# A change to a kernel

A Trainium2 kernel in raw Bass. Each change is traced through the code before it is run; then its result is given, and at the end why.

## The inputs

From the reference program:

~~~python
D_MODEL = 1024
BATCH = 1
SEQ = 512
DEPTH = 2
N_A_LAYERS = DEPTH // 2
N_B_LAYERS = DEPTH - N_A_LAYERS
HEAD_DIM = 64
SB_HEADS = D_MODEL // HEAD_DIM
NSA_HEADS = D_MODEL // HEAD_DIM
NSA_KV_GROUPS = 4
NSA_HPG = NSA_HEADS // NSA_KV_GROUPS
CMP_LEN = 32
CMP_STRIDE = 16
CMP_HIDDEN = 256
SEL_LEN = 64
SEL_TOPK = 16
WINDOW = 512
D_FF = 4 * D_MODEL
ROPE_THETA = 500000.0
ROT_DIM = HEAD_DIM // 4
Q_BLOCK = 128
NORM_EPS = 1e-5
NEG = -1e30
FORCED_SCORE = 1e6
DEPTH_2 = 1
MIX_WIDTH = D_MODEL
SWA_Q_HEADS = 8
SWA_KV_HEADS = 2
SWA_GROUP = SWA_Q_HEADS // SWA_KV_HEADS
WINDOW_2 = 128
BLOCK = 128
DIFF_HEADS = 4
DIFF_VDIM = 2 * HEAD_DIM
SWA_Q_COLS = SWA_Q_HEADS * HEAD_DIM
SWA_KV_COLS = SWA_KV_HEADS * HEAD_DIM
DIFF_QK_COLS = DIFF_HEADS * 2 * HEAD_DIM
DIFF_V_COLS = DIFF_HEADS * DIFF_VDIM
IN_COLS = SWA_Q_COLS + 2 * SWA_KV_COLS + 2 * DIFF_QK_COLS + DIFF_V_COLS
SWA_OUT = SWA_Q_HEADS * HEAD_DIM
DIFF_OUT = DIFF_HEADS * DIFF_VDIM
MEM_LEN = 256
CROSS_HEADS = 4
def setup_inputs(seed=0):
    out = dict(first_inputs(seed))
    for name, value in second_inputs(seed + 1).items():
        if name != "x":
            out[name + "_2"] = value
    return out
def setup_inputs(seed=0):
    import zlib
    import numpy as np
    out = dict(_drawn_inputs(seed))
    spreads = {}
    factors = {'kv_norm': 8.0,
     'nsa_gate_b': 4.53,
     'g_mix_2': 4.641,
     'sinks_2': 8.0,
     'lambda_q1_2': 6.379,
     'lambda_k1_2': 4.569,
     'lambda_k2_2': 4.039,
     'g_diff_2': 5.433,
     'g_cross_2': 8.0,
     'g_mem_2': 8.0,
     'g_mlp_2': 10.011,
     'g_final_2': 8.33}
    for name, (base, spread) in spreads.items():
        noise = np.random.default_rng([zlib.crc32(name.encode()), seed]).standard_normal(out[name].shape)
        drawn = base * np.exp(spread * noise) if base else spread * noise
        out[name] = __import__('jax').numpy.asarray(drawn.astype(out[name].dtype))
    for name, factor in factors.items():
        out[name] = (out[name] * factor).astype(out[name].dtype)
    return out
~~~

## The kernel

This version passes the check below. Parts that the changes do not touch are left out, as marked.

~~~python
import concourse.bass as bass
from concourse import mybir
from concourse.alu_op_type import AluOpType as ALU
from contextlib import ExitStack
import numpy as np
F32 = mybir.dt.float32
F32R = mybir.dt.float32r
I32 = mybir.dt.int32
ACT = mybir.ActivationFunctionType
AXL = mybir.AxisListType
P = 128
S = 512
D = 1024
KT = D // P
QT = S // P
MEM = 256
HD = 64
BLK = 256
CH = 4
NCMP = 31
NCP = 32
EPS = 1e-5
NEG = -1e30
BIG = 3e38
# ... lines 25 to 40 left out
QOFF = {3: 0, 2: 512, 0: 896, 1: 1024}
KOFF = {0: 0, 1: 512, 3: 896, 2: 1024}
CW = 1280
def build_program(nc, dram, out, upto=None):
    b = FIRST
    last_block = NBLK if upto is None else upto
    with ExitStack() as ctx:
        base = [(nc.sbuf_base + 63) // 64 * 64]
        def place(name, shape, dt=F32, at=None):
            size = 4 * int(np.prod(shape[1:]))
            size = (size + 31) // 32 * 32
            if at is None:
                at = base[0]
                base[0] += size
            return nc.alloc_sbuf_tensor_at(name, shape, dt, offset=at)
        def sem(name):
            return ctx.enter_context(nc.semaphore(name))
        KB = 1024
        x = place("x_res", [P, KT, S])
        HOFF = base[0]
# ... lines 61 to 67 left out
        AOFF = base[0]
        base[0] += 48 * KB
        NOFF = base[0]
        nrm = place("nrm", [P, 2, S])
        rstd = place("rstd", [P, S])
        XOFF = base[0]
        v_slc = place("v_slc", [P, QT, 256])
        v_win = place("v_win", [P, QT, 256])
# ... lines 76 to 88 stand in the diff
        sinT = place("sinT", [P, S])
        gain = place("gain", [P, len(GAINS), KT])
        gate_b = place("gate_b", [P, 48])
        sinks = place("sinks", [P, 8])
        nsink = place("nsink", [P, 8])
        cpos = place("cpos", [P, 2, 16])
        w2c = place("w2c", [P, 2, 2, HD])
        anyv = place("anyv", [P, 4])
# ... lines 97 to 100 left out
        stat_max, stat_nm, stat_sum, stat_rc, stat_fac, stat_sink = (small[:, :, k, :] for k in range(6))
# ... lines 102 to 120 left out
        q_rot = place("q_rot", [P, KT, S], at=AOFF + 16 * KB)
        probs = place("probs", [P, 2, CW], at=HOFF)
        probsT = place("probsT", [P, 2, CW], at=HOFF + 10 * KB)
        nq_rot = place("nq_rot", [P, 2, S], at=HOFF + 20 * KB)
        nq_plain = place("nq_plain", [P, 2, S], at=HOFF + 24 * KB)
        nk_slc = place("nk_slc", [P, S], at=HOFF + 28 * KB)
        nk_win = place("nk_win", [P, S], at=HOFF + 30 * KB)
        nv_slc = place("nv_slc", [P, QT, HD], at=NOFF)
# ... lines 129 to 136 stand in the diff
        va = place("va", [P, QT, P], at=AOFF + 26 * KB)
        vd = place("vd", [P, QT, 512], at=AOFF + 28 * KB)
        ka_dup = place("ka_dup", [P, 2, S], at=AOFF + 36 * KB)
        od = place("od", [P, 4, S], at=AOFF + 40 * KB)
        aq_s = place("aq_s", [P, 2, S], at=HOFF + 20 * KB)
        ak_s = place("ak_s", [P, S], at=HOFF + 24 * KB)
        av_s = place("av_s", [P, QT, HD], at=NOFF)
        dq_s = place("dq_s", [P, S], at=HOFF + 26 * KB)
# ... lines 145 to 153 left out
        ps = ctx.enter_context(nc.psum_tensor("ps", [P, 8, S], F32))
        flat = ps[:, :, :].rearrange("p a b -> p (a b)")
        sc = flat[:, 0:3 * S]
        pt = flat[:, 3 * S:6 * S]
# ... lines 158 to 162 left out
        out_stored, shifted, dup_k, dup_a = sem("out_stored"), sem("shifted"), sem("dup_k"), sem("dup_a")
        sq_ready, sq_used, std_ready, rstd_ready = sem("sq_ready"), sem("sq_used"), sem("std_ready"), sem("rstd_ready")
        y_ready, hhi_ready, h_ready, xn_ready = sem("y_ready"), sem("hhi_ready"), sem("h_ready"), sem("xn_ready")
        relu_ready, hid_y, hid_hi, hid_ready = sem("relu_ready"), sem("hid_y"), sem("hid_hi"), sem("hid_ready")
        (b_qk, b_v, z_done, zs_ready, nabs_ready, e_ready, l_ready, sp_ready, cum_done, arg_ready, a_ready, bpv_done,
         bhi_done, blo_done) = (sem("b_" + n) for n in ("qk", "v", "z", "zs", "nabs", "e", "l", "sp", "cum", "arg", "a",
                                                       "pv", "hi", "lo"))
        (st_qk, st_v, s_done, mx_ready, nm_ready, p_ready, esink_ready, den_ready, rc_ready, fac_ready, pn_ready, t_done,
         pt_copied, pv_done, ohi_done, olo_done) = (sem("s_" + n) for n in (
             "qk", "v", "s", "mx", "nm", "p", "esink", "den", "rc", "fac", "pn", "t", "ptc", "pv", "ohi", "olo"))
        b_added, b_hi, b_split, half_ready, cgel, cexp, ccmp, ccmp_done = (sem("c_" + n) for n in (
            "add", "bhi", "bsplit", "half", "gel", "exp", "cmp", "done"))
        rope_mm, rope_a, rope_b, rope_ready = sem("rope_mm"), sem("rope_a"), sem("rope_b"), sem("rope_ready")
        gsum, gexp, g_ready, lam_s, lam_e, consts_ready = sem("gsum"), sem("gexp"), sem("g_ready"), sem("lam_s"), sem("lam_e"), sem("consts_ready")
        trig_v, trig_a = sem("trig_v"), sem("trig_a")
        dsq, dsum, dstd, drstd, dy, dhi, dlo = (sem("d_" + n) for n in ("sq", "sum", "std", "rstd", "y", "hi", "lo"))
        def wait(eng, s, value):
            if not isinstance(value, int) or value > 0:
# ... lines 181 to 186 stand in the diff
        for i, (name, src, n, at, mode) in enumerate([
                ("mix0", x, S, 0, "split"), ("mlp0", x, S, b["mlp0"], "split"), ("kv", x, S, b["kv"], "split"),
                ("mix1", x, S, b["q"], "split"), ("mlp1", x, S, b["mlp1"], "split"), ("final1", x, S, b["in"], "place"),
                ("mix2", x, S, b["in"], "split"), ("mem", mem, MEM, b["ckv"], "split"), ("cross", x, S, b["cq"], "split"),
                ("mlp2", x, S, b["mlp2"], "split"), ("final2", x, S, NBLK, "place")]):
            NORMS[name] = dict(i=i, s=splits, pl=places, src=src, n=n, at=at, mode=mode, g=GAINS.index(name))
            splits += mode == "split"
            places += mode == "place"
        def tensor_norm(pe, name):
            k = NORMS[name]
            wait(pe, std_ready, k["i"])
            wait(pe, tile_free, 4 + 2 * k["at"])
# ... lines 199 to 211 left out
            wait(act, tile_free, 4 + 2 * k["at"])
# ... lines 213 to 221 left out
                wait(act, tile_done, 2 * k["at"])
# ... lines 223 to 277 left out
        def tensor_block_T(pe, blk, par, r_hi, r_lo, n, ready=None, tiles=(0, 1)):
# ... lines 279 to 288 left out
        def tensor_block_N(pe, blk, par, plan):
            pe.wait_ge(split_ready, blk + 1)
            for j, parts in plan:
                pe.wait_ge(tile_free, 2 * blk + j + 1)
                for tt, c0, cn, at in parts:
                    for k in range(KT):
                        mm = three(pe, ps[:, 2 * par + j, at:at + cn], h_hi[:, k, tt * P:tt * P + P],
# ... lines 296 to 302 left out
        def tensor_linear_T(pe, first, n, r_hi, r_lo, tokens=S, ready=None):
# ... lines 304 to 309 left out
        def vector_linear(dve, first, n, evacuate):
            def step(i, u):
                next_split(dve, "vector", first, i, u)
                for j in (0, 1):
                    dve.wait_ge(tile_done, 2 * (first + 2 * i + u) + j + 1)
                    evacuate(i, u, j, 2 * ((first + u) % 2) + j).then_inc(tile_free, 1)
# ... lines 316 to 364 left out
        def vector_mlp(dve, m):
            first = b["mlp%d" % m]
            def body(c):
                for q in range(8):
# ... lines 369 to 371 left out
                    for j in (0, 1):
                        bank = ps[:, 2 * ((first + q) % 2) + j, :]
                        dve.wait_ge(tile_done, 2 * blk + j + 1)
                        if q >= 4:
                            t = 2 * (q - 4) + j
                            dve.tensor_tensor(x[:, t, :], bank, x[:, t, :], ALU.add).then_inc(tile_free, 1)
# ... lines 378 to 381 left out
                        wait(dve, hid_ready, n)
                        dve.scalar_tensor_tensor(out=hid_buf[:, 0, :], in0=bank, scalar=0.0, in1=relu_buf[:, t % 2, :],
                                                 op0=ALU.max, op1=ALU.mult).then_inc(tile_free, 1)
                        dve.wait_ge(tile_free, 2 * blk + j + 5)
                        dve.wait_ge(hid_hi, n + 1)
                        dve.tensor_tensor(o_lo[:, t, :], hid_buf[:, 0, :], f32(o_hi[:, t, :]), ALU.subtract).then_inc(hid_ready, 1)
            chunk_steps(dve, first, body)
        relu_buf = place("relu_buf", [P, 2, S], at=NOFF)
        hid_buf = place("hid_buf", [P, 1, S], at=NOFF + 4 * KB)
# ... lines 391 to 412 stand in the diff
            def z(it, u):
                n = 2 * it + u
                r = slice(HD * u, HD * u + HD)
                pe.wait_ge(b_qk, it + 1)
                wait(pe, zs_ready, n)
                for j in range(QT):
                    mm = pe.matmul(sc[:, KOFF[j]:KOFF[j] + S - P * j], sb_ks[r, P * j:P * j + P], sb_qs[r, P * j:S],
                                   start=True, stop=True)
                mm.then_inc(z_done, 1)
            def cum(it, u):
                n = 2 * it + u
                pe.wait_ge(sp_ready, n + 1)
                wait(pe, arg_ready, n)
                for j in range(QT):
                    for i in range(j, QT):
                        mm = pe.matmul(pt[:, KOFF[j] + P * (i - j):KOFF[j] + S - P * j], upper[:, :] if i == j else ones[:, :],
                                       spl[:, KOFF[i]:KOFF[i] + S - P * i], start=(i == j), stop=(i == QT - 1))
                mm.then_inc(cum_done, 1)
            def pv(it, u):
                n = 2 * it + u
                pe.wait_ge(a_ready, n + 1)
                pe.wait_ge(b_v, it + 1)
                wait(pe, blo_done, n)
                for j in range(QT):
# ... lines 437 to 443 stand in the diff
                act.wait_ge(nabs_ready, n + 1)
                act.activation(soft[:, :], soft[:, :], ACT.Exp).then_inc(e_ready, 1)
                act.wait_ge(e_ready, n + 1)
                act.activation(soft[:, :], soft[:, :], ACT.Ln, bias=1.0).then_inc(l_ready, 1)
            def weights(it, u):
                n = 2 * it + u
                act.wait_ge(arg_ready, n + 1)
                act.activation(stick[:, u, :], stick[:, u, :], ACT.Exp).then_inc(a_ready, 1)
            def high(it, u):
                n = 2 * it + u
# ... lines 454 to 465 stand in the diff
                                                   op0=ALU.mult, op1=ALU.min)
                ins.then_inc(zs_ready, 1)
                dve.wait_ge(zs_ready, n + 1)
                dve.scalar_tensor_tensor(out=soft[:, :], in0=zs[:, u, :], scalar=-1.0, in1=zs[:, u, :], op0=ALU.mult,
                                         op1=ALU.min).then_inc(nabs_ready, 1)
            def argument(it, u):
                n = 2 * it + u
                dve.wait_ge(cum_done, n + 1)
                wait(dve, bpv_done, n - 1)
                dve.tensor_tensor(stick[:, u, :], zs[:, u, :], pt[:, 0:CW], ALU.subtract).then_inc(arg_ready, 1)
            def softplus(it, u):
                n = 2 * it + u
                dve.wait_ge(l_ready, n + 1)
                wait(dve, cum_done, n)
                dve.scalar_tensor_tensor(out=spl[:, :], in0=zs[:, u, :], scalar=0.0, in1=soft[:, :], op0=ALU.max,
                                         op1=ALU.add).then_inc(sp_ready, 1)
            def low(it, u):
                n = 2 * it + u
# ... lines 484 to 502 stand in the diff
        def scores_causal(q, k):
            return [(sc[:, QOFF[t]:QOFF[t] + P * (t + 1)], q[:, P * t:P * t + P], k[:, 0:P * (t + 1)], True, True) for t in range(QT)]
        def turns_causal(par):
            return [(pt[:, KOFF[j] + P * (t - j):KOFF[j] + P * (t - j) + P], probs[:, par, QOFF[t] + P * j:QOFF[t] + P * j + P])
                    for j in range(QT) for t in range(j, QT)]
        def values_causal(o, v, par, first, last):
# ... lines 509 to 537 stand in the diff
        def swa_units():
            units = []
            for g in range(4):
                r = slice(HD * (g % 2), HD * (g % 2) + HD)
                par = g % 2
                o = ps[r, 6 + g % 2, :]
                scores, regions, turns, values = [], [], [], []
                for t in range(QT):
# ... lines 546 to 553 left out
                units.append(dict(par=par, head=g, branch=0, opens=True, closes=True, bank=6 + g % 2, rows=r, scores=scores,
                                  regions=regions, turns=turns, copy=(P, 7 * P), values=values))
            return units
        def diff_units():
            units = []
            for c in range(2):
                r = slice(HD * c, HD * c + HD)
                units.append(dict(par=c, head=0, branch=c, opens=(c == 0), closes=(c == 1), bank=6, rows=slice(0, P),
                                  scores=scores_causal(dq_s[r, :], dk_s[r, :]),
                                  regions=[(t, QOFF[t], P * (t + 1), m_causal[:, S - P * (t + 1):S]) for t in range(QT)],
                                  turns=turns_causal(c), copy=(P, CW),
                                  values=values_causal(ps[:, 6, :], lambda j: dv_s[:, j, :], c, c == 0, c == 1)))
            return units
        def cross_units():
            units = []
            for u in range(2):
                scores, values = [], []
# ... lines 571 to 574 left out
                for mt in range(2):
                    for j in range(2):
                        values.append((ps[:, 6 + mt, :], cv_s[:, j, MEM * u + P * mt:MEM * u + P * mt + P],
                                       probsT[:, u, S * j:S * j + S], j == 0, j == 1))
                units.append(dict(par=u, head=u, branch=0, opens=True, closes=True, bank=None, rows=slice(0, P), scores=scores,
                                  regions=[(t, MEM * t, MEM, None) for t in range(QT)],
                                  turns=[(pt[:, S * j + P * t:S * j + P * t + P], probs[:, u, MEM * t + P * j:MEM * t + P * j + P])
# ... lines 582 to 587 stand in the diff
                                        ("diff", 4, diff_units(), HD ** -0.5), ("cross", 2, cross_units(), MEM ** -0.5)]:
            closes = sum(u["closes"] for u in units)
            ATT[name] = dict(n0=n0, o0=o0, i0=i0, its=its, units=units, scale=scale, closes=closes)
            n0 += its * len(units)
            o0 += its * closes
            i0 += its
        def unit_no(a, it, v):
            return a["n0"] + len(a["units"]) * it + v
        def output_no(a, it, v):
            return a["o0"] + a["closes"] * it + sum(u["closes"] for u in a["units"][:v])
        def tensor_attention(pe, name):
            a = ATT[name]
            U = a["units"]
            def scores(it, v):
                if v == 0:
                    pe.wait_ge(st_qk, a["i0"] + it + 1)
                wait(pe, mx_ready, unit_no(a, it, v))
                for o, l, r, first, last in U[v]["scores"]:
                    mm = pe.matmul(o, l, r, start=first, stop=last)
                mm.then_inc(s_done, 1)
            def turn(it, v):
                pe.wait_ge(pn_ready, unit_no(a, it, v) + 1)
                wait(pe, pt_copied, unit_no(a, it, v))
                for o, i in U[v]["turns"]:
                    mm = pe.transpose(o, i, ident[:, :])
                mm.then_inc(t_done, 1)
            def values(it, v):
                pe.wait_ge(pt_copied, unit_no(a, it, v) + 1)
                if v == 0:
                    pe.wait_ge(st_v, a["i0"] + it + 1)
                if U[v]["opens"]:
                    back = 1 if name in ("nsa", "swa") else 0
                    wait(pe, olo_done, output_no(a, it, v) - back)
# ... lines 621 to 632 stand in the diff
                act.activation(probsT[0:rows, U[v]["par"], 0:width], pt[0:rows, 0:width], ACT.Copy).then_inc(pt_copied, 1)
# ... lines 634 to 639 stand in the diff
                    sk = sinks[:, bass.ds(h, 1)] if not isinstance(h, int) else sinks[:, h:h + 1]
                    for t in range(QT):
                        ins = act.activation(stat_sink[:, par, t:t + 1], stat_nm[:, par, t:t + 1], ACT.Exp, bias=sk)
                for t, at, w, mask in U[v]["regions"]:
                    ins = act.activation(probs[:, par, at:at + w], probs[:, par, at:at + w], ACT.Exp,
                                         bias=stat_nm[:, par, t:t + 1], accum_out=stat_sum[:, par, t:t + 1])
                ins.then_inc(p_ready, 1)
            def high(it, v):
                if not U[v]["closes"]:
                    return
                act.wait_ge(pv_done, unit_no(a, it, v) + 1)
                r = U[v]["rows"]
                if name == "nsa":
                    ins = act.activation(o_hi[r, 2 * it + U[v]["head"] // 2, :], ps[r, U[v]["bank"], :], ACT.Copy)
                elif name == "swa":
                    ins = act.activation(o_hi[r, 2 * it + U[v]["head"] // 2, :], ps[r, U[v]["bank"], :], ACT.Copy)
                elif name == "diff":
                    ins = act.activation(od[:, it, 0:S // 2], ps[:, 6, 0:S // 2], ACT.Copy)
                else:
# ... lines 659 to 665 stand in the diff
            def largest(it, v):
                n = unit_no(a, it, v)
# ... lines 668 to 673 stand in the diff
                        dve.tensor_scalar(probs[:, par, at:at + w], sc[:, at:at + w], a["scale"], None, ALU.mult)
                        ins = dve.tensor_reduce(stat_max[:, par, t:t + 1], sc[:, at:at + w], AXL.X, ALU.max)
                    else:
                        ins = dve.tensor_tensor_reduce(probs[:, par, at:at + w], sc[:, at:at + w], mask, a["scale"], -BIG,
                                                       ALU.add, ALU.max, stat_max[:, par, t:t + 1])
                ins.then_inc(mx_ready, 1)
                dve.wait_ge(mx_ready, n + 1)
                if name == "swa":
                    h = 4 * it + U[v]["head"]
                    sk = nsink[:, bass.ds(h, 1)] if not isinstance(h, int) else nsink[:, h:h + 1]
                    dve.tensor_scalar(stat_nm[:, par, :], stat_max[:, par, :], -1.0, sk, ALU.mult, ALU.min).then_inc(nm_ready, 1)
                else:
                    dve.tensor_scalar(stat_nm[:, par, :], stat_max[:, par, :], -a["scale"] if name == "cross" else -1.0, None,
                                      ALU.mult).then_inc(nm_ready, 1)
# ... lines 688 to 693 stand in the diff
                    dve.tensor_tensor(stat_sum[:, par, :], stat_sum[:, par, :], stat_sink[:, par, :], ALU.add).then_inc(den_ready, 1)
                    dve.wait_ge(den_ready, n - a["n0"] + 1)
                dve.reciprocal(stat_rc[:, par, :], total[:, par, :]).then_inc(rc_ready, 1)
# ... lines 697 to 720 stand in the diff
            def low(it, v):
                if not U[v]["closes"]:
                    return
                r = U[v]["rows"]
                dve.wait_ge(ohi_done, output_no(a, it, v) + 1)
                if name in ("nsa", "swa"):
                    t = 2 * it + U[v]["head"] // 2
                    ins = dve.tensor_tensor(o_lo[r, t, :], ps[r, U[v]["bank"], :], f32(o_hi[r, t, :]), ALU.subtract)
                elif name == "diff":
                    ins = dve.tensor_copy(od[:, it, S // 2:S], ps[:, 6, S // 2:S])
                else:
                    for mt in range(2):
# ... lines 733 to 757 stand in the diff
            pool_attention(pool, "nsa", [(tile_free, 4 + 2 * b["nsa_o"]), (rope_ready, 12), (g_ready, 1), (dup_k, 256), (ccmp_done, 2)],
# ... lines 759 to 765 stand in the diff
                           lambda k: [(av_s[:, :, :], va[:, :, span(HD * k, HD)])])
        def pool_diff(pool):
            pool_attention(pool, "diff", [],
                           lambda h: [(dq_s[:, :], inp[:, 4 + h, :]), (dk_s[:, :], inp[:, 8 + h, :])],
                           lambda h: [(dv_s[:, :, :], vd[:, :, span(P * h, P)])])
# ... lines 771 to 775 left out
        def tensor_rope(pe, name, src, rot, first):
# ... lines 777 to 779 left out
            def tile(i, u):
                wait(pe, rope_b, r0 + 2 * i + u)
                pe.matmul(ps[:, 4 + (r0 + u) % 2, :], rot[:, :], src(2 * i + u), start=True, stop=True).then_inc(rope_mm, 1)
# ... lines 783 to 798 left out
        TC = 4 * NCMP
        def tensor_compress(pe):
            for c in range(2):
                for half in range(2):
# ... lines 803 to 805 left out
                    for j in (0, 1):
                        pe.wait_ge(tile_free, 2 * blk + j + 1)
                        for k in range(KT):
                            w = slice(j * P, j * P + P)
                            r = slice((16 * c + 8 * half + k) * TC, (16 * c + 8 * half + k + 1) * TC)
                            mm = three(pe, ps[:, 2 * (blk % 2) + j, 0:TC], w_hi[:, blk % 2, k, w], w_lo[:, blk % 2, k, w],
                                       bh[:, r], bl[:, r], k == 0, k == KT - 1)
                        mm.then_inc(tile_done, 1)
            pe.wait_ge(cgel, 7)
            for rows in (slice(0, HD), slice(HD, P)):
                for m in range(2):
# ... lines 817 to 833 stand in the diff
                    pool.dma_start(e_cmp[0:HD, c, g, :], src).then_inc(shifted, 16)
                    pool.dma_start(e_cmp[HD:P, c, g, 0:S - 1], src[:, 1:S]).then_inc(shifted, 16)
            pool.wait_ge(shifted, 256)
            for c in range(2):
                wait(pool, b_split, c)
                for g in range(4):
                    e = e_cmp[:, c, g, 0:16 * 32].rearrange("p (n j l) -> p j n l", j=8, l=2)
                    for half in range(2):
                        n = slice(half, half + NCMP)
                        pool.tensor_tensor(b_raw[:, 8 * half:8 * half + 8, g, :], e[:, :, n, 0],
                                           cpos[:, c, 8 * half:8 * half + 8].unsqueeze(2).broadcast_to([P, 8, NCMP]),
                                           ALU.add).then_inc(b_added, 1)
# ... lines 846 to 861 left out
        cexpb = place("cexpb", [P, 4 * TC], at=HOFF + 4 * KB)
        def vector_compress(dve):
            raw = b_raw[:, :, :, :].rearrange("p a b c -> p (a b c)")
            for c in range(2):
                dve.wait_ge(b_hi, c + 1)
                dve.tensor_tensor(bl[:, 16 * TC * c:16 * TC * (c + 1)], raw, f32(bh[:, 16 * TC * c:16 * TC * (c + 1)]),
                                  ALU.subtract).then_inc(b_split, 1)
            for c in range(2):
                for half in range(2):
# ... lines 871 to 873 left out
                    for j in (0, 1):
                        dve.wait_ge(tile_done, 2 * blk + j + 1)
                        bank = ps[:, 2 * (blk % 2) + j, 0:TC]
                        if half == 0:
                            dve.tensor_copy(cpre[:, c, j, :], bank).then_inc(tile_free, 1)
                        else:
                            dve.wait_ge(tile_free, 4 + 2 * blk)
                            dve.tensor_tensor(cpre[:, c, j, :], bank, cpre[:, c, j, :], ALU.add).then_inc(tile_free, 1)
# ... lines 882 to 887 stand in the diff
            dve.wait_ge(cgel, 2)
            dve.tensor_tensor(cexpb[:, :], w, u, ALU.mult).then_inc(cgel, 1)
            dve.wait_ge(cgel, 3)
            dve.tensor_scalar(cexpb[:, :], cexpb[:, :], -2.0 * 0.7978845608028654, EXP_MOST, ALU.mult, ALU.min).then_inc(cgel, 1)
            dve.wait_ge(cexp, 1)
            dve.tensor_scalar(cexpb[:, :], cexpb[:, :], 1.0, None, ALU.add).then_inc(cgel, 1)
# ... lines 894 to 903 stand in the diff
                pe.matmul(ps[:, 5, :], ones[:, :], nrm[:, 0, :], start=True, stop=True).then_inc(dsum, 1)
        def scalar_dnorm(act):
            for h in range(4):
                act.wait_ge(olo_done, ATT["diff"]["o0"] + h + 1)
                wait(act, dhi, h)
                act.activation(nrm[:, 0, :], od[:, h, :], ACT.Square).then_inc(dsq, 1)
                act.wait_ge(dsum, h + 1)
                wait(act, dy, h)
                act.activation(rstd[:, :], ps[:, 5, :], ACT.Sqrt, bias=eps_c[:, 0:1], scale=1.0 / P).then_inc(dstd, 1)
                act.wait_ge(dy, h + 1)
                act.activation(o_hi[:, 4 + h, :], nrm[:, 1, :], ACT.Copy).then_inc(dhi, 1)
        def vector_dnorm(dve):
            for h in range(4):
                dve.wait_ge(dstd, h + 1)
                dve.reciprocal(rstd[:, :], rstd[:, :]).then_inc(drstd, 1)
# ... lines 919 to 993 left out
        def _(sp):
# ... lines 995 to 1007 left out
        def _(pool):
# ... lines 1009 to 1032 left out
        def _(pe):
# ... lines 1034 to 1052 left out
            tensor_block_N(pe, b["gate"], b["gate"] % 2, GATES)
# ... lines 1054 to 1057 left out
            tensor_attention(pe, "nsa")
# ... lines 1059 to 1073 left out
            tensor_attention(pe, "swa")
# ... lines 1075 to 1085 left out
            pe.wait_ge(olo_done, ATT["cross"]["o0"] + 4)
# ... lines 1087 to 1091 left out
        def _(act):
            act.dma_start(x[:, :, :], dram["xT"]).then_inc(x_landed, 16)
            for name, t in CONSTS:
                act.dma_start(full(t), dram[name]).then_inc(const_landed, 16)
            scalar_consts(act)
# ... lines 1097 to 1102 stand in the diff
            scalar_mlp(act, 0)
            if stop("kv"):
                return
            scalar_norm(act, "kv")
            scalar_linear(act, b["kv"], 6)
# ... lines 1108 to 1137 left out
        def _(dve):
# ... lines 1139 to 1264 left out
    rows = lambda a: np.ascontiguousarray(np.broadcast_to(a, (P,) + a.shape))
# ... lines 1266 to 1271 left out
        w2c=np.ascontiguousarray(i["cmp_w2"].reshape(2, 2, P, HD).transpose(2, 0, 1, 3)),
# ... lines 1273 to 1286 left out
~~~

## The check

Each version is built for the chip and then run in the instruction-level simulator with its race detector on. The run must end, and the outputs must be finite and agree with the reference within bounds. A version can fail by a data race, a semaphore race, a deadlock, NaN or inf, wrong values, a read of memory that it has not written, or a refusal by the build. The simulator fills memory that was never written with NaN and refuses most reads of bytes that still belong to an earlier tile.

## Change 1, to the kernel above

~~~diff
--- before.py
+++ after.py
@@ -76,13 +76,14 @@
         k_cmp = place("k_cmp", [P, 4, NCP])
         v_cmp = place("v_cmp", [P, 4, HD])
         gates = place("gates", [P, QT, 48])
-        m_sb = place("m_sb", [P, S])
+        pcmp = place("pcmp", [P, S])
+        m_sb = place("m_sb", [P, S], at=XOFF)
         m_causal = place("m_causal", [P, S])
         m_swa = place("m_swa", [P, 2 * P])
         m_cmp = place("m_cmp", [P, QT, NCP])
         ident = place("ident", [P, P])
         ones = place("ones", [P, P])
-        upper = place("upper", [P, P])
+        upper = place("upper", [P, P], at=XOFF + 4 * KB)
         rot1 = place("rot1", [P, P])
         rot2 = place("rot2", [P, P])
         cosT = place("cosT", [P, S])
@@ -129,8 +130,11 @@
         nv_win = place("nv_win", [P, QT, HD], at=NOFF + KB)
         nk_cmp = place("nk_cmp", [P, NCP], at=NOFF + 2 * KB)
         nv_cmp = place("nv_cmp", [P, HD], at=NOFF + 2 * KB + 256)
+        cstat = place("cstat", [P, 4, 16], at=NOFF + 2 * KB + 512)
+        cmpT = place("cmpT", [P, S], at=NOFF + 3 * KB)
         cpre = place("cpre", [P, 2, 2, 4 * NCMP], at=HOFF)
         cwork = place("cwork", [P, 2, 2, 4 * NCMP], at=HOFF + 2 * KB)
+        cval = place("cval", [P, 2, 4, 4, NCP], at=HOFF + 6 * KB)
         rope_t = place("rope_t", [P, 2, S], at=NOFF)
         rope_i = place("rope_i", [P, S], I32, at=NOFF)
         inp = place("inp", [P, 13, S], at=AOFF)
@@ -181,6 +185,7 @@
                 eng.wait_ge(s, value)
         def f32(ap):
             return ap.bitcast(F32)
+        print("left", nc.sbuf_usable_end - base[0])
         NORMS = {}
         splits = 0
         places = 0
@@ -391,22 +396,22 @@
         eps_c = place("eps_c", [P, 1])
         assert base[0] <= nc.sbuf_usable_end, (base[0], nc.sbuf_usable_end)
         def pipelined(eng, iterations, units, parts):
-            for v in range(units):
+            most = max(lag for lag, _ in parts)
+            ahead = min(iterations, -(-most // units))
+            def step(it, v):
                 for lag, part in parts:
-                    if v >= lag:
-                        part(0, v - lag)
-            if iterations > 1:
-                with eng.Fori(1, iterations) as it:
+                    back, unit = divmod(v - lag, units)
+                    if not isinstance(it, int) or 0 <= it + back < iterations:
+                        part(it + back, unit)
+            for it in range(ahead):
+                for v in range(units):
+                    step(it, v)
+            if ahead < iterations:
+                with eng.Fori(ahead, iterations) as it:
                     for v in range(units):
-                        for lag, part in parts:
-                            if v >= lag:
-                                part(it, v - lag)
-                            else:
-                                part(it - 1, v - lag + units)
-            for v in range(units, units + max(lag for lag, _ in parts)):
-                for lag, part in parts:
-                    if v - lag < units:
-                        part(iterations - 1, v - lag)
+                        step(it, v)
+            for v in range(most):
+                step(iterations + v // units, v % units)
         SBH = 16
         def tensor_sb(pe):
             pe.wait_ge(tile_free, 4 + 2 * b["sb_o"])
@@ -437,7 +442,7 @@
                     mm = pe.matmul(ps[HD * u:HD * u + HD, 6 + u, P * j:S], sb_vs[:, j, HD * u:HD * u + HD],
                                    stick[:, u, KOFF[j]:KOFF[j] + S - P * j], start=(j == 0), stop=(j == QT - 1))
                 mm.then_inc(bpv_done, 1)
-            pipelined(pe, SBH // 2, 2, [(0, z), (1, cum), (2, pv)])
+            pipelined(pe, SBH // 2, 2, [(0, z), (3, pv), (1, cum)])
         def scalar_sb(act):
             def softplus(it, u):
                 n = 2 * it + u
@@ -454,12 +459,13 @@
                 r = slice(HD * u, HD * u + HD)
                 act.wait_ge(bpv_done, n + 1)
                 act.activation(o_hi[r, it, :], ps[r, 6 + u, :], ACT.Copy).then_inc(bhi_done, 1)
-            pipelined(act, SBH // 2, 2, [(0, softplus), (1, weights), (2, high)])
+            pipelined(act, SBH // 2, 2, [(3, high), (0, softplus), (1, weights)])
         def vector_sb(dve):
             def masked(it, u):
                 n = 2 * it + u
                 dve.wait_ge(z_done, n + 1)
                 wait(dve, sp_ready, n)
+                wait(dve, arg_ready, n - 1)
                 for j in range(QT):
                     c = slice(KOFF[j], KOFF[j] + S - P * j)
                     ins = dve.scalar_tensor_tensor(out=zs[:, u, c], in0=sc[:, c], scalar=HD ** -0.5, in1=m_sb[:, 0:S - P * j],
@@ -484,19 +490,24 @@
                 r = slice(HD * u, HD * u + HD)
                 dve.wait_ge(bhi_done, n + 1)
                 dve.tensor_tensor(o_lo[r, it, :], ps[r, 6 + u, :], f32(o_hi[r, it, :]), ALU.subtract).then_inc(blo_done, 1)
-            pipelined(dve, SBH // 2, 2, [(0, masked), (1, argument), (0, softplus), (2, low)])
+            pipelined(dve, SBH // 2, 2, [(0, masked), (3, low), (0, softplus), (1, argument)])
         def pool_sb(pool):
             pool.wait_ge(tile_free, 4 + 2 * b["sb_o"])
-            def stage(p):
+            def queries_keys(p):
                 wait(pool, z_done, 2 * p)
                 pool.tensor_copy(sb_qs[:, :], sb_qk[:, p, :])
                 pool.tensor_copy(sb_ks[:, :], sb_qk[:, 8 + p, :]).then_inc(b_qk, 1)
+            def pair_values(p):
                 wait(pool, bpv_done, 2 * p)
                 src = sb_v[:, :, bass.ds(P * p, P)] if not isinstance(p, int) else sb_v[:, :, P * p:P * p + P]
                 pool.tensor_copy(sb_vs[:, :, :], src).then_inc(b_v, 1)
-            stage(0)
-            with pool.Fori(1, SBH // 2) as p:
-                stage(p)
+            queries_keys(0)
+            queries_keys(1)
+            pair_values(0)
+            with pool.Fori(2, SBH // 2) as p:
+                queries_keys(p)
+                pair_values(p - 1)
+            pair_values(SBH // 2 - 1)
         CAUSAL_Q = [(t, QOFF[t], P * (t + 1)) for t in range(QT)]
         def heads_of(first_unit, iterations, units):
             return dict(base=first_unit, its=iterations, units=len(units), kinds=units)
@@ -509,29 +520,27 @@
             return [(o[:, P * j:S], v(j), probsT[:, par, KOFF[j]:KOFF[j] + S - P * j], first and j == 0, last and j == QT - 1)
                     for j in range(QT)]
         def nsa_units():
-            units = []
+            def compressed(hh):
+                r = slice(NCP * hh, NCP * hh + NCP)
+                return (ps[HD * (hh % 2):HD * (hh % 2) + HD, 6 + hh % 2, :], nv_cmp[r, :], cmpT[r, :], True, False)
+            units = [dict(par=0, head=0, branch=2, opens=True, closes=False, bank=6, rows=slice(0, HD),
+                          scores=[(sc[:, S * (hh % 2) + 2 * NCP * t + NCP * (hh // 2):S * (hh % 2) + 2 * NCP * t + NCP * (hh // 2) + NCP],
+                                   nq_plain[HD * (hh % 2):HD * (hh % 2) + HD, hh // 2, P * t:P * t + P],
+                                   nk_cmp[HD * (hh % 2):HD * (hh % 2) + HD, :], True, True) for t in range(QT) for hh in range(4)],
+                          turns=[(pt[:, P * t:P * t + P], pcmp[:, P * t:P * t + P]) for t in range(QT)],
+                          values=[compressed(0)])]
             for hh in range(4):
                 r = slice(HD * (hh % 2), HD * (hh % 2) + HD)
                 o = ps[r, 6 + hh % 2, :]
-                for br, (q, k, v) in enumerate([(nq_rot, nk_slc, nv_slc), (nq_rot, nk_win, nv_win), (nq_plain, None, None)]):
-                    n = 3 * hh + br
-                    par = n % 2
-                    unit = dict(par=par, head=hh, branch=br, opens=(br == 0), closes=(br == 2), bank=6 + hh % 2, rows=r)
-                    if br < 2:
-                        unit.update(
-                            scores=scores_causal(q[r, hh // 2, :], k[r, :]),
-                            regions=[(t, QOFF[t], P * (t + 1), m_causal[:, S - P * (t + 1):S]) for t in range(QT)],
-                            turns=turns_causal(par), copy=(P, CW),
-                            values=values_causal(o, lambda j, v=v: v[:, j, :], par, br == 0, False))
-                    else:
-                        unit.update(
-                            scores=[(sc[:, NCP * t:NCP * t + NCP], q[r, hh // 2, P * t:P * t + P], nk_cmp[r, :], True, True)
-                                    for t in range(QT)],
-                            regions=[(t, NCP * t, NCP, m_cmp[:, t, :]) for t in range(QT)],
-                            turns=[(pt[0:NCP, P * t:P * t + P], probs[:, par, NCP * t:NCP * t + NCP]) for t in range(QT)],
-                            copy=(NCP, S),
-                            values=[(o, nv_cmp[0:NCP, :], probsT[0:NCP, par, 0:S], False, True)])
-                    units.append(unit)
+                for br, (k, v) in enumerate([(nk_slc, nv_slc), (nk_win, nv_win)]):
+                    par = len(units) % 2
+                    first = [compressed(hh)] if br == 0 and hh > 0 else []
+                    units.append(dict(
+                        par=par, head=hh, branch=br, opens=(br == 0 and hh > 0), closes=(br == 1), bank=6 + hh % 2, rows=r,
+                        scores=scores_causal(nq_rot[r, hh // 2, :], k[r, :]),
+                        regions=[(t, QOFF[t], P * (t + 1), m_causal[:, S - P * (t + 1):S]) for t in range(QT)],
+                        turns=turns_causal(par), copy=(P, CW),
+                        values=first + values_causal(o, lambda j, v=v: v[:, j, :], par, False, br == 1)))
             return units
         SWQ = {0: 0, 1: 128, 2: 512, 3: 768}
         SWK = {0: 0, 1: 256, 2: 512, 3: 768}
@@ -582,6 +591,42 @@
                                          for j in range(2) for t in range(QT)],
                                   copy=(P, 2 * S), values=values))
             return units
+        grid = lambda ap: ap.rearrange("p (a b c) -> p a b c", a=QT, b=4)
+        rows_of = lambda ap: ap.rearrange("p (a b) -> p a b", b=NCP)
+        cmp4 = lambda ap: ap.rearrange("p (a b) -> p a b", a=QT)
+        def scalar_cmp_copy(act, a, it, n):
+            act.wait_ge(t_done, n + 1)
+            wait(act, pv_done, n)
+            act.activation(cmpT[:, :], pt[:, 0:S], ACT.Copy).then_inc(pt_copied, 1)
+        def scalar_cmp_exp(act, it, n):
+            act.wait_ge(nm_ready, n + 1)
+            act.activation(pcmp[:, :], pcmp[:, :], ACT.Exp, scale=HD ** -0.5).then_inc(p_ready, 1)
+        def vector_cmp_largest(dve, it, n):
+            pc = pcmp[:, :]
+            for odd in (0, 1):
+                s = sc[:, S * odd:S * odd + 8 * NCP].rearrange("p (t h n) -> p t h n", t=QT, h=2)
+                d = pc.rearrange("p (t h o n) -> p t h o n", t=QT, h=2, o=2)[:, :, :, odd, :]
+                ins = dve.tensor_tensor(d, s, m_cmp[:, :, :].unsqueeze(2).broadcast_to([P, QT, 2, NCP]), ALU.add)
+            ins.then_inc(mx_ready, 1)
+            dve.wait_ge(mx_ready, n + 1)
+            dve.tensor_reduce(cstat[:, 0, :], rows_of(pc), AXL.X, ALU.max).then_inc(cs_max, 1)
+            dve.wait_ge(cs_max, it + 1)
+            dve.tensor_tensor(rows_of(pc), rows_of(pc), cstat[:, 0, :].unsqueeze(2).broadcast_to([P, 16, NCP]),
+                              ALU.subtract).then_inc(nm_ready, 1)
+        def vector_cmp_normal(dve, it, n):
+            pc = pcmp[:, :]
+            dve.wait_ge(p_ready, n + 1)
+            dve.tensor_reduce(cstat[:, 1, :], rows_of(pc), AXL.X, ALU.add).then_inc(cs_sum, 1)
+            g = gates[:, :, span(4 * it, 4)]
+            dve.tensor_tensor(cmp4(cstat[:, 2, :]), g, anyv[:, :].unsqueeze(2).broadcast_to([P, QT, 4]), ALU.mult).then_inc(cs_gate, 1)
+            dve.wait_ge(cs_sum, it + 1)
+            dve.reciprocal(cstat[:, 1, :], cstat[:, 1, :]).then_inc(cs_rc, 1)
+            dve.wait_ge(cs_rc, it + 1)
+            dve.wait_ge(cs_gate, it + 1)
+            dve.tensor_tensor(cstat[:, 3, :], cstat[:, 1, :], cstat[:, 2, :], ALU.mult).then_inc(cs_fac, 1)
+            dve.wait_ge(cs_fac, it + 1)
+            dve.tensor_tensor(rows_of(pc), rows_of(pc), cstat[:, 3, :].unsqueeze(2).broadcast_to([P, 16, NCP]),
+                              ALU.mult).then_inc(pn_ready, 1)
         ATT = {}
         n0 = o0 = i0 = 0
         for name, its, units, scale in [("nsa", 4, nsa_units(), HD ** -0.5), ("swa", 2, swa_units(), HD ** -0.5),
@@ -621,12 +666,15 @@
                 for o, l, r, first, last in U[v]["values"]:
                     mm = pe.matmul(o, l, r, start=first, stop=last)
                 mm.then_inc(pv_done, 1)
-            pipelined(pe, a["its"], len(U), [(0, scores), (1, turn), (2, values)])
+            pipelined(pe, a["its"], len(U), [(0, scores), (2, turn), (3, values)])
         def scalar_attention(act, name):
             a = ATT[name]
             U = a["units"]
             def copy(it, v):
                 n = unit_no(a, it, v)
+                if name == "nsa" and v == 0:
+                    scalar_cmp_copy(act, a, it, n)
+                    return
                 rows, width = U[v]["copy"]
                 act.wait_ge(t_done, n + 1)
                 wait(act, pv_done, n - 1)
@@ -634,6 +682,9 @@
             def expo(it, v):
                 n = unit_no(a, it, v)
                 par = U[v]["par"]
+                if name == "nsa" and v == 0:
+                    scalar_cmp_exp(act, it, n)
+                    return
                 act.wait_ge(nm_ready, n + 1)
                 if name == "swa":
                     h = 4 * it + U[v]["head"]
@@ -659,7 +710,7 @@
                     for mt in range(2):
                         ins = act.activation(o_hi[:, 4 * it + 2 * v + mt, :], ps[:, 6 + mt, :], ACT.Copy)
                 ins.then_inc(ohi_done, 1)
-            pipelined(act, a["its"], len(U), [(1, copy), (0, expo), (2, high)])
+            pipelined(act, a["its"], len(U), [(2, copy), (0, expo), (3, high)])
         def vector_attention(dve, name):
             a = ATT[name]
             U = a["units"]
@@ -668,6 +719,9 @@
                 par = U[v]["par"]
                 dve.wait_ge(s_done, n + 1)
                 wait(dve, t_done, n - 1)
+                if name == "nsa" and v == 0:
+                    vector_cmp_largest(dve, it, n)
+                    return
                 dve.sem_inc(begun)
                 for t, at, w, mask in U[v]["regions"]:
                     if mask is None:
@@ -688,6 +742,9 @@
             def normal(it, v):
                 n = unit_no(a, it, v)
                 par = U[v]["par"]
+                if name == "nsa" and v == 0:
+                    vector_cmp_normal(dve, it, n)
+                    return
                 dve.wait_ge(p_ready, n + 1)
                 total = stat_sum
                 if name == "swa":
@@ -697,24 +754,20 @@
                 dve.wait_ge(rc_ready, n + 1)
                 fac = stat_fac
                 if name == "nsa":
-                    order = (1, 2, 0)[U[v]["branch"]]
-                    c = 16 * order + 4 * it + U[v]["head"]
+                    c = 16 * (U[v]["branch"] + 1)
+                    c = c + 4 * it + U[v]["head"]
                     g = gates[:, :, bass.ds(c, 1)] if not isinstance(c, int) else gates[:, :, c:c + 1]
                     dve.tensor_tensor(stat_fac[:, par, :], stat_rc[:, par, :], g.rearrange("p a b -> p (a b)"), ALU.mult).then_inc(fac_ready, 1)
-                    fn = n + 1
+                    fn = 8 * it + v
                 elif name == "diff":
                     dve.tensor_scalar(stat_fac[:, par, :], stat_rc[:, par, :], neglam[:, 0:1] if v == 1 else 1.0, None,
                                       ALU.mult).then_inc(fac_ready, 1)
-                    fn = n - a["n0"] + ATT["swa"]["n0"] + 1
+                    fn = n - a["n0"] + 33
                 else:
                     fac = stat_rc
                     fn = None
                 if fn is not None:
                     dve.wait_ge(fac_ready, fn)
-                if name == "nsa" and U[v]["branch"] == 2:
-                    dve.tensor_tensor(stat_rc[:, par, :], stat_fac[:, par, :], anyv[:, :], ALU.mult).then_inc(den2, 1)
-                    dve.wait_ge(den2, 4 * it + U[v]["head"] + 1)
-                    fac = stat_rc
                 for t, at, w, mask in U[v]["regions"]:
                     ins = dve.tensor_scalar(probs[:, par, at:at + w], probs[:, par, at:at + w], fac[:, par, t:t + 1], None, ALU.mult)
                 ins.then_inc(pn_ready, 1)
@@ -733,25 +786,33 @@
                         t = 4 * it + 2 * v + mt
                         ins = dve.tensor_tensor(o_lo[:, t, :], ps[:, 6 + mt, :], f32(o_hi[:, t, :]), ALU.subtract)
                 ins.then_inc(olo_done, 1)
-            pipelined(dve, a["its"], len(U), [(0, largest), (0, normal), (2, low)])
-        den2 = sem("den2")
+            pipelined(dve, a["its"], len(U), [(0, largest), (1, normal), (3, low)])
+        cs_max, cs_sum, cs_gate, cs_rc, cs_fac = (sem("cs_" + n) for n in ("max", "sum", "gate", "rc", "fac"))
         begun = sem("begun")
         def pool_attention(pool, name, first, qk, vals):
             a = ATT[name]
             for s, value in first:
                 pool.wait_ge(s, value)
-            def stage(it):
+            def queries_keys(it):
                 wait(pool, s_done, a["n0"] + len(a["units"]) * it)
                 for d, s in qk(it):
                     ins = pool.tensor_copy(d, s)
                 ins.then_inc(st_qk, 1)
+            def turn_values(it):
                 wait(pool, pv_done, a["n0"] + len(a["units"]) * it)
                 for d, s in vals(it):
                     ins = pool.tensor_copy(d, s)
                 ins.then_inc(st_v, 1)
-            stage(0)
-            with pool.Fori(1, a["its"]) as it:
-                stage(it)
+            late = 1 if len(a["units"]) < 3 else 0
+            for it in range(1 + late):
+                queries_keys(it)
+            turn_values(0)
+            if 1 + late < a["its"]:
+                with pool.Fori(1 + late, a["its"]) as it:
+                    queries_keys(it)
+                    turn_values(it - late)
+            for it in range(a["its"] - late, a["its"]):
+                turn_values(it)
         def span(start, n):
             return bass.ds(start, n) if not isinstance(start, int) else slice(start, start + n)
         def pool_nsa(pool):
@@ -759,7 +820,7 @@
                            lambda g: [(nq_rot[:, :, :], q_rot[:, span(2 * g, 2), :]), (nq_plain[:, :, :], q_plain[:, span(2 * g, 2), :]),
                                       (nk_slc[:, :], k_slc[:, g, :]), (nk_win[:, :], k_win[:, g, :]), (nk_cmp[:, :], k_cmp[:, g, :])],
                            lambda g: [(nv_slc[:, :, :], v_slc[:, :, span(HD * g, HD)]), (nv_win[:, :, :], v_win[:, :, span(HD * g, HD)]),
-                                      (nv_cmp[0:NCP, :], v_cmp[0:NCP, g, :])])
+                                      (nv_cmp[:, :], v_cmp[:, g, :])])
         def pool_swa(pool):
             pool_attention(pool, "swa", [(tile_free, 4 + 2 * b["out"]), (rope_ready, 25), (dup_a, 64)],
                            lambda k: [(aq_s[:, :, :], inp[:, span(2 * k, 2), :]), (ak_s[:, :], ka_dup[:, k, :])],
@@ -817,17 +878,16 @@
                     pe.matmul(ps[rows, 5, 0:TC], w2c[:, 0, m, :], cwork[:, 0, m, :], start=(m == 0), stop=(m == 1))
             for g in range(4):
                 for m in range(2):
-                    mm = pe.matmul(ps[0:NCMP, 6, HD * g:HD * g + HD], cwork[:, 1, m, NCMP * g:NCMP * g + NCMP], w2c[:, 1, m, :],
-                                   start=(m == 0), stop=(m == 1))
+                    mm = pe.matmul(ps[:, 6, HD * g:HD * g + HD], cval[:, m, g, :, :].rearrange("p a b -> p (a b)"),
+                                   w2c[:, 1, m, :], start=(m == 0), stop=(m == 1))
             mm.then_inc(ccmp, 1)
         bh = o_hi[:, :, :].rearrange("p a b -> p (a b)")
         bl = o_lo[:, :, :].rearrange("p a b -> p (a b)")
         def pool_compress(pool):
             pool.wait_ge(tile_free, 4 + 2 * (b["kv"] + 2))
             pool.memset(k_cmp[:, :, :], 0.0).then_inc(half_ready, 1)
-            pool.memset(v_cmp[:, :, :], 0.0).then_inc(half_ready, 1)
             pool.memset(e_cmp[:, :, :, S - 1:S], 0.0).then_inc(half_ready, 1)
-            pool.wait_ge(half_ready, 3)
+            pool.wait_ge(half_ready, 2)
             for c in range(2):
                 for g in range(4):
                     src = kv_nat[HD * (g % 2):HD * (g % 2) + HD, 2 * c + g // 2, :]
@@ -882,6 +942,7 @@
             u = cpre[:, :, :, :].rearrange("p a b c -> p (a b c)")
             w = cwork[:, :, :, :].rearrange("p a b c -> p (a b c)")
             dve.wait_ge(tile_free, 4 + 2 * b["q"])
+            dve.memset(cval[:, :, :, :, NCMP:NCP], 0.0)
             dve.tensor_tensor(w, u, u, ALU.mult).then_inc(cgel, 1)
             dve.wait_ge(cgel, 1)
             dve.tensor_scalar(w, w, 0.044715, 1.0, ALU.mult, ALU.add).then_inc(cgel, 1)
@@ -894,10 +955,16 @@
             dve.wait_ge(cgel, 5)
             dve.reciprocal(cexpb[:, :], cexpb[:, :]).then_inc(cgel, 1)
             dve.wait_ge(cgel, 6)
-            dve.tensor_tensor(w, cexpb[:, :], u, ALU.mult).then_inc(cgel, 1)
+            half = 2 * TC
+            dve.tensor_tensor(w[:, 0:half], cexpb[:, 0:half], u[:, 0:half], ALU.mult)
+            for m in range(2):
+                four = lambda ap: ap[:, half + TC * m:half + TC * (m + 1)].rearrange(
+                    "p (g n) -> p g n", g=4).unsqueeze(2).broadcast_to([P, 4, 4, NCMP])
+                ins = dve.tensor_tensor(cval[:, m, :, :, 0:NCMP], four(cexpb[:, :]), four(u), ALU.mult)
+            ins.then_inc(cgel, 1)
             dve.wait_ge(ccmp, 1)
             dve.tensor_copy(k_cmp[:, :, 0:NCMP], ps[:, 5, 0:TC].rearrange("p (g n) -> p g n", g=4)).then_inc(ccmp_done, 1)
-            dve.tensor_copy(v_cmp[0:NCMP, :, :], ps[0:NCMP, 6, 0:4 * HD].rearrange("p (g n) -> p g n", g=4)).then_inc(ccmp_done, 1)
+            dve.tensor_copy(v_cmp[:, :, :], ps[:, 6, 0:4 * HD].rearrange("p (g n) -> p g n", g=4)).then_inc(ccmp_done, 1)
         def tensor_dnorm(pe):
             for h in range(4):
                 pe.wait_ge(dsq, h + 1)
@@ -1097,6 +1164,7 @@
             scalar_split(act, 0, 0, 0)
             scalar_norm(act, "mix0")
             scalar_linear(act, b["sb_qkv"], 12)
+            act.preload_act_table_set("natural_log_exp_and_others")
             scalar_sb(act)
             scalar_linear(act, b["sb_o"], 4)
             scalar_norm(act, "mlp0")
~~~

### Trace

1. The hunks in order.
- Placement: `pcmp` is new (2 KiB); `m_sb` moves to XOFF and `upper` to XOFF+4 KiB.
- New aliases: `cstat`, `cmpT`, `cval`. A build-time print.
- `pipelined` is rewritten for lags longer than one iteration.
- The sb stages get new lags (pv, high, low at 3), an added `arg_ready` wait and a split pool stage.
- `nsa_units`: 12 units per group become 9. Unit 0 computes the compressed branch of all four heads through `pcmp`, `cmpT`, PSUM banks 0, 1, 3, 6.
- New helpers use the `cs_*` semaphores.
- Attention lags become 2 and 3; early returns are added for `name == "nsa" and v == 0`; `fac_ready` targets change; `den2` is removed.
- Pool staging is split. `nv_cmp` and `v_cmp` take all 128 rows; `cval` feeds the value matmul; one memset is removed; a table preload is added.

2. Space. `m_sb` (2048 B) and `upper` (512 B) leave the bump allocator and `pcmp` (2048 B) enters it, so the total falls by 512 B. `cstat` occupies NOFF+2560 to 2816 and follows `nv_cmp`, which ends at 2560. `cmpT` is NOFF+3072 to 5120, over the tail of `nrm` and the head of `rstd`. Does a norm run during nsa? The pool stage waits for `rope_ready` 12 first, and the printed norms lie before or after the attention. `cval` is 2·4·4·32·4 = 4096 B at HOFF+6 KiB, past `cexpb`, which ends at HOFF+4 KiB+1984. Other left-out placements at XOFF or HOFF cannot be checked.

3. `m_sb` and `upper` now lie under `v_slc` and `v_win`. Their readers are `masked` (DVE) and `cum` (PE) in the sb layer. `v_slc` and `v_win` hold the layer-two values and are consumed by `pool_nsa`, after the kv blocks. The sb layer and its MLP precede those, so no overlap of lifetimes shows in the printed lines.

4. `pipelined` for sb: units 2, most 3, ahead 2. Steps it=0,1 are static, the loop covers 2..7, and the tail is step(8,0), step(8,1), step(9,0). For lag 3, v=0 gives divmod(-3,2) = (-2,1), so step(2,0) runs pair 0, u=1, that is n=1 = 4-3. The tail reaches n=15 at step 18, since step(9,0) gives 9-2=7, u=1. Correct.

5. sb waits at step n. PE runs z(n), pv(n-3), cum(n-1). DVE runs masked(n), low(n-3), softplus(n), argument(n-1). Can masked(n) overwrite `zs[:, u]` before argument(n-2) has read it? `wait(dve, arg_ready, n - 1)` closes that. `argument(m)` needs `bpv_done` m-1, which is pv(m-2), issued before cum(m). `softplus(n)` needs `cum_done` n, and cum(n-1) needs `sp_ready` n from the previous DVE step. low(n-3) needs high(n-3), first in ACT step n, which needs pv(n-3), issued before cum(n-1). No cycle.

6. sb pool. `queries_keys(1)` waits `z_done` 2, then `pair_values(0)` runs with no wait. pv(0) sits in PE step 3, after z(3), which needs `b_qk` 2. At p=2, `queries_keys` waits `z_done` 4 = z(3), and `pair_values(1)` waits `bpv_done` 2 = pv(1) in step 4, whose z(4) has `b_qk` 3. This proceeds.

7. Compression. `half_ready` now has two increments and the wait is 2. The column memset of `cval` precedes, on DVE, the write whose increment makes `cgel` 7, which PE awaits; the Trainium skill states that VectorE's queue is strict FIFO. `cval[:, m, g]` gives 128 stationary columns, so `ps[:, 6, ...]` has 128 rows and `v_cmp` is fully written without its old memset. The four-way operands have three free dims. Each start/stop pair finishes before the next start in that bank.

8. nsa unit 0 geometry. Scores go to 512·(hh%2)+64t+32·(hh//2). The row tiles at partitions 0 and 64 use banks 0 and 1, which respects the skill's PSUM rule that different row tiles must not write one bank at the same time. `d` selects column 128t+64h+32o+n = 128t+32hh+n. The transposed rows are 32hh+n, matching `nv_cmp[r, :]` and `cmpT[r, :]` at 0/32/64/96, the starts the skill lists for TensorE. DVE adds one PSUM input and one SBUF mask, which is legal.

9. Counts per unit, semaphore by semaphore, for nsa with nine units.
- `s_done`, `t_done`, `pv_done`: one each in PE for every v.
- `mx_ready`, `nm_ready`: unit 0 increments both in `vector_cmp_largest`.
- `p_ready`, `pt_copied`, `pn_ready`: unit 0 increments each in its helper.
- `begun`: unit 0 returns before `dve.sem_inc(begun)`. Any waiter is left out.
- `fac_ready`: unit 0 does not increment it, and the target became `fn = 8 * it + v`. At it=0, v=1 that is 1; at it=1, v=1 it is 9 after 8 earlier ones. Exact. diff uses n - n0 + 33, after 32 nsa increments. Exact.
- `rc_ready`: the ordinary path does `dve.reciprocal(stat_rc[:, par, :], total[:, par, :]).then_inc(rc_ready, 1)` and next `dve.wait_ge(rc_ready, n + 1)`. Does unit 0 contribute? `vector_cmp_normal` increments `cs_sum`, `cs_gate`, `cs_rc`, `cs_fac` and `pn_ready`; its reciprocal goes to `cs_rc`. It does not touch `rc_ready`.

10. First trips of DVE with parts (0, largest), (1, normal), (3, low). Step 0: largest(0) by the cmp helper. Step 1: largest(1), then normal(0) through `vector_cmp_normal`, leaving `rc_ready` at 0. Step 2: largest(2), then normal(1). Here `n = unit_no(a, it, v)` = 0 + 9·0 + 1 = 1. The reciprocal raises `rc_ready` to 1 and the next instruction waits for 2.

11. Can another increment raise it? The only printed increment of `rc_ready` is this reciprocal, on the same DVE queue. The next one belongs to normal(2), behind the blocked wait. In the code before the change every unit took this path, so n+1 was the exact count from n=0; a hidden extra increment would have made that wait loose. The wait cannot be met.

12. What stands still: `pn_ready` stays at 1, so PE's turn(1) (`pe.wait_ge(pn_ready, unit_no(...) + 1)` = 2) blocks, and ACT's copy(1) then waits for `t_done` 2. Every engine reaches a wait. No numerical result is compared, because the run never ends.

13. Remaining places. PE/ACT/DVE lags otherwise close: `cmpT` reuse is held by `wait(act, pv_done, n)`; `probsT` reuse by `pv_done` n-1; opening units need `olo_done` one output back, so the previous user of that bank is drained. Pool's `late` is 1 only for two-unit attentions, whose counts close: at it=1 `queries_keys` waits n0+2 scores.

14. Weighing: the fault of step 10 is certain on every schedule, and it occurs on the first ordinary nsa unit. No printed fault precedes it; the unseen XOFF/HOFF aliases are only possible ones. The forecast is a hang: DVE waits for `rc_ready` 2 with only 1 ever posted, because the compressed unit counts in `unit_no` but not in `rc_ready`.

Verdict before the run: it deadlocks (chance of passing: 3 in 100).

### Result

The version deadlocked.

~~~text
DeadlockException: Deadlock detected!
simulate(): machine quiescent with 19 timeline(s) still parked — deadlock:
  Core 0: DVE waits for an instruction of its own.
  The program has branches, so an instruction said to be still to come may never run.
  Core 0: DVE is stuck at I-9732 (TensorTensor, kernel.py:760): s_rc (Sem148) is 1 and must be >= 2. DVE I-9748 (Reciprocal, kernel.p
~~~

## Trying a fix

Step 10 found it: DVE's I-9732, the `stat_fac` TensorTensor at kernel.py:760, needs `s_rc` (Sem148) at 2 and sees 1. The message is cut inside I-9748's entry. This repair counts ordinary units only, in nsa and in the three attentions after its four skipped increments.

~~~diff
--- before.py
+++ after.py
@@ -752,5 +752,5 @@
                     dve.wait_ge(den_ready, n - a["n0"] + 1)
                 dve.reciprocal(stat_rc[:, par, :], total[:, par, :]).then_inc(rc_ready, 1)
-                dve.wait_ge(rc_ready, n + 1)
+                dve.wait_ge(rc_ready, 8 * it + v if name == "nsa" else n - 3)
                 fac = stat_fac
                 if name == "nsa":
~~~

In nsa, unit v from 1 to 8 now waits for 8·it+v, exactly the reciprocals posted so far. The 32nd closes nsa; swa starts at n = 36 and waits for 33, and diff and cross continue that count. The risks are a left-out waiter on `begun`, which unit 0 still skips, and the unseen aliases at XOFF and HOFF. The count itself is exact, so a pass is more likely than not. Chance of passing: 77 in 100.

The patched version passed the check.

The pass confirms the count: DVE gets through all attentions, and `begun` and the left-out aliases, which the forecast named as open, did not fail in the simulator; the patched version was not run on a chip. The patch cures the fault and adds no order, since each wait still asks for its own reciprocal. It gives nothing up. Raising `rc_ready` once in unit 0 would also mend it.

## Why change 1 failed

The deciding rule comes from the code: a wait on a running unit number needs one increment from every unit counted, or a target that leaves out the units that post none. Before the change every unit took the common path through `normal`, so n + 1 was exact. A chip would hang too (not run): the Trainium skill lists unsatisfiable semaphore waits among the usual causes of kernel hangs.

The trace in hindsight. Steps 9 to 11 decided it: the per-semaphore count found `rc_ready` missing from unit 0, and the first-trip walk gave 1 against a required 2. Recounted: `fac_ready` is exact, since eight ordinary units per group give 8·it + v and 32 before diff; the sb tail ends at n = 15; `cexpb` ends at HOFF+6080, below `cval` at HOFF+6144. Step 1 is too broad in saying that unit 0 computes the compressed branch of all four heads: it does their scores, softmax and transposes, but its `values=[compressed(0)]` multiplies by the values for head 0 only. Heads 1 to 3 get that product in units 3, 5 and 7, through `first`, in banks 7, 6 and 7. This does not touch the count of `rc_ready`.

Steps 2 and 3 rested partly on left-out placements and block order, and step 9 left any waiter on `begun` open. The deadlock alone settles none of these, but the patched version passed with those lines unchanged, so in the simulator they do not fail.

To carry over. When one unit kind of a pipelined loop gets its own helper and an early return, list every semaphore whose waits use the running unit number and check that the helper increments each one, or that the target was recounted as `fac_ready` was here.
